# A change to a kernel

A Trainium2 kernel in Tile. Each change is traced through the code before it is run; then its result is given, and at the end why.

## The inputs

From the reference program:

~~~python
D_MODEL = 1024
BATCH = 1
SEQ = 2048
DEPTH = 1
CHUNK = 64
HEAD_DIM = 64
SGU_BLOCK = 128
A_GROUPS = 4
A_WIDTH = A_GROUPS * HEAD_DIM
B_HEADS = 6
B_WIDTH = B_HEADS * HEAD_DIM
DECAY_LORA = 64
AAA_LORA = 64
MV_LORA = 32
C_HEADS = 6
C_WIDTH = C_HEADS * HEAD_DIM
LEFT_CHUNKS = 8
BAND = (LEFT_CHUNKS + 1) * CHUNK
REL_CLIP = 256
MIX_WIDTH = A_WIDTH + B_WIDTH + C_WIDTH
A_COLS = 3 * A_WIDTH
B_SHIFT_COLS = 3 * B_WIDTH + DECAY_LORA + AAA_LORA
B_COLS = B_SHIFT_COLS + B_WIDTH
C_COLS = 4 * C_WIDTH
PROJ_COLS = A_COLS + B_COLS + C_COLS
DEEPNORM_ALPHA = (2 * DEPTH) ** 0.25
DEEPNORM_BETA = (8 * DEPTH) ** -0.25
LN_EPS = 1e-5
GN_EPS = 64e-5
kernel_name = 'hybrid_sgu_rwkv7_chunkattn_deepnorm'
_first_inputs = setup_inputs
_narrow_inputs = setup_inputs
~~~

The reference program's inputs, by name, type and shape:

~~~text
x: float32 [1, 2048, 1024]
c: float32 [1, 1024]
w_ada: float32 [1, 1024, 3072]
b_ada: float32 [1, 3072]
w_in: float32 [1, 1024, 3968]
sgu_ln_g: float32 [1, 256]
sgu_ln_b: float32 [1, 256]
w_spatial: float32 [1, 4, 128, 128]
b_spatial: float32 [1, 4, 128]
mu_shift: float32 [1, 1280]
w_decay0: float32 [1, 384]
w_decay2: float32 [1, 64, 384]
a0: float32 [1, 384]
a2: float32 [1, 64, 384]
k_k: float32 [1, 384]
k_a: float32 [1, 384]
r_k: float32 [1, 6, 64]
lnx_g: float32 [1, 384]
lnx_b: float32 [1, 384]
v0: float32 [0, 384]
v1: float32 [0, 384, 32]
v2: float32 [0, 32, 384]
rel_bias: float32 [1, 6, 513]
w_out: float32 [1, 1024, 1024]
ln_g: float32 [1, 1024]
ln_b: float32 [1, 1024]
~~~

## The kernel

This version passes the check below. Parts that the changes do not touch are left out, as marked.

~~~python
import math
from contextlib import ExitStack
import concourse.bass as bass
import concourse.tile as tile
from concourse import mybir
from concourse._compat import with_exitstack
F32 = mybir.dt.float32
F32R = mybir.dt.float32r
AF = mybir.ActivationFunctionType
ALU = mybir.AluOpType
AX = mybir.AxisListType
T = 2048
D = 1024
KT = 8
U = 512
NU = T // U
HALF = 2
C = 64
NOSYNC = mybir.DependencyInfo(mybir.DependencyClass.NoSync, mybir.DependencyReason.DATA)
NC8 = U // C
NKEY = 640
HPO = 2000
L1, L2, L3 = 1.2, 1.4, 1.6
LQ, LS, LT4, LT1 = 2.6, 1.4, 1.2, 1.0
EHALF = 0.6065306597126334 / 2
ALPHA = 2.0 ** 0.25
G_U, G_V, G_G = 0, 2, 4
G_R, G_K, G_VB, G_LO, G_GB = 6, 9, 12, 15, 16
G_Q, G_KC, G_VC, G_GC = 19, 22, 25, 28
P_C, P_BADA, P_MULO = 0, 8, 32
P_PAIR, N_PAIR = 33, 10
P_SGU = P_PAIR + 3 * N_PAIR
NPV = P_SGU + 4
K_ID, K_CENT, K_ONES, K_MASK, K_WM, K_B2, K_T0 = 0, 128, 256, 384, 512, 640, 642
NCST = 642
@with_exitstack
def kernel_body(
    ctx: ExitStack, tc: tile.TileContext,
    x: bass.AP, wada: bass.AP, win: bass.AP, wout: bass.AP, pv: bass.AP,
    cst: bass.AP, lora: bass.AP, wst: bass.AP, bsb: bass.AP, btab: bass.AP,
    lng: bass.AP, lnb: bass.AP, out: bass.AP,
):
    nc = tc.nc
    PE, V, A, G, SP = nc.tensor, nc.vector, nc.scalar, nc.gpsimd, nc.sync
    pool = ctx.enter_context(tc.tile_pool(name="sb", bufs=1))
    psum = ctx.enter_context(tc.tile_pool(name="ps", bufs=1, space=bass.MemoryType.PSUM))
    dram = ctx.enter_context(tc.tile_pool(name="dr", bufs=1, space=bass.MemoryType.DRAM))
    cnt = [0]
    def sb(shape, tag, bufs=1, dt=F32):
        cnt[0] += 1
        return pool.tile(shape, dt, tag=tag, bufs=bufs, name=f"{tag}_{cnt[0]}")
    def ps(tag, bufs, shape=(128, 512)):
        cnt[0] += 1
        return psum.tile(list(shape), F32, tag=tag, bufs=bufs, name=f"{tag}_{cnt[0]}")
    def pj():
        return ps("pj", 2)
    def at():
        return ps("at", 1)
    def rw():
        return ps("rw", 1)
    def rwp():
        return ps("rwp", 1)
    clk = [0.0]
    last_pe = [None]
    def in_order(ins, t):
        if last_pe[0] is not None:
            tc.add_manual_dep(ins, last_pe[0], NOSYNC, reason="order of the tensor engine")
        last_pe[0] = ins.name
        clk[0] += t
    def mm(o, l, r, start=True, stop=True):
        n = math.prod(r.shape[1:])
        i = PE.matmul(o, l, r, start=start, stop=stop)
        in_order(i.ins, n * (0.000417 if r.dtype == F32R else 0.00167))
    def tr(o, i, idn):
        x = PE.transpose(o, i, idn)
        in_order(x.ins, 0.00084 * i.shape[0])
    def after(t):
        return clk[0] + t
    pvt = sb([128, NPV], "pvt")
    SP.dma_start(pvt, pv)
    kc = sb([128, NCST], "kc")
    SP.dma_start(kc, cst[:, 0:NCST])
    ident = kc[:, K_ID:K_ID + 128]
    cent = kc[:, K_CENT:K_CENT + 128]
    ones_b = kc[:, K_ONES:K_ONES + 128]
# ... lines 86 to 88 left out
    thc = sb([128, 8], "thc")
    A.activation(thc, pvt[:, P_C:P_C + 8], AF.Tanh, scale=0.5)
    sc = sb([128, 8], "sc")
    V.scalar_tensor_tensor(sc, thc, 1.0, pvt[:, P_C:P_C + 8], ALU.add, ALU.mult)
    V.tensor_scalar(sc, sc, 0.5, None, ALU.mult)
    mod = sb([128, 24], "mod")
    ones1 = sb([128, 1], "ones1")
    G.memset(ones1, 1.0)
    def mod_acc(w):
        acc = sb([128, 128], "macc", bufs=2)
        V.tensor_scalar(acc, w[:, 0, :], sc[:, 0:1], None, ALU.mult)
        for k in range(1, KT):
            V.scalar_tensor_tensor(acc, w[:, k, :], sc[:, k:k + 1], acc, ALU.mult, ALU.add)
        return acc
    def mod_col(b, w, on_pe=False, acc=None):
        pm = pj()
        if on_pe:
            for k in range(KT):
                mm(pm[:, 0:1], w[:, k, :], sc[:, k:k + 1], k == 0, k == KT - 1)
        else:
            mm(pm[:, 0:1], acc or mod_acc(w), ones1)
        bias = pvt[:, P_BADA + b:P_BADA + b + 1]
        if b < 8:
            V.tensor_tensor(mod[:, b:b + 1], pm[:, 0:1], bias, ALU.add)
        else:
            V.scalar_tensor_tensor(mod[:, b:b + 1], pm[:, 0:1], 1.0, bias, ALU.add, ALU.add)
    slots = [("wl", 2), ("wl", 2), ("wh", 2), ("wh", 2), ("ns", 1), ("ar", 1), ("bk", 1), ("bt", 1),
             ("sv", 1), ("sav", 1), ("lr", 1), ("lr", 1), ("wl", 2), ("wl", 2), ("wh", 2), ("wh", 2)]
    xq0 = []
    def x_first(k0, n, tag, bufs):
        xq = sb([128, 4, 128 * n], tag, bufs=bufs)
        SP.dma_start(xq, x[0:U, k0 * 128:(k0 + n) * 128].rearrange("(i p) d -> p i d", p=128))
        for j in range(n):
            xq0.append(xq[:, :, j * 128:(j + 1) * 128])
    def h_tile(k, xk, h):
        pt = pj()
        for i in range(4):
            tr(pt[:, i * 128:(i + 1) * 128], xk[:, i, :], ident)
        hi = sb([128, U], f"hh{k}", dt=F32R)
        lo = sb([128, U], f"hl{k}", dt=F32R)
        h32 = sb([128, U], "h32", bufs=2)
        A.activation(h32, pt, AF.Identity, bias=mod[:, k:k + 1], scale=mod[:, 8 + k:9 + k])
        V.tensor_copy(hi, h32)
        V.tensor_tensor(lo, h32, hi.bitcast(F32), ALU.subtract)
        h[0].append(hi)
        h[1].append(lo)
    h0 = ([], [])
    for n in range(16):
        b = (n // 2) + 8 * (n % 2)
        tag, bufs = slots[n]
        if tag != "lr":
            w = sb([128, KT, 128], tag, bufs=bufs)
        elif n == 10:
            w2 = sb([128, 2, KT, 128], tag, bufs=bufs)
            w = w2[:, 0]
        else:
            w = w2[:, 1]
        SP.dma_start(w, wada[b])
        if n in (0, 4):
            x_first(n // 2, 2, "gb", 2)
        elif n in (7, 9, 11, 13):
            x_first((n + 1) // 2, 1, "gate" if n < 10 else "gateb", 2)
        mod_col(b, w, n % 3 == 2)
        if n % 2:
            h_tile(n // 2, xq0[n // 2], h0)
    omu = sb([128, 40], "omu")
    V.tensor_scalar(omu[:, 0:34], pvt[:, P_MULO:P_MULO + 34], -1.0, 1.0, ALU.mult, ALU.add)
    hp = sb([128, 3, 6], "hp")
    for p in range(3):
        b = P_PAIR + p * N_PAIR
        V.tensor_scalar(hp[:, p, 0:1], pvt[:, b + 3:b + 4], 0.5, None, ALU.mult)
        V.tensor_scalar(hp[:, p, 1:2], pvt[:, b + 4:b + 5], 0.5, None, ALU.mult)
        V.tensor_scalar(hp[:, p, 2:3], pvt[:, b + 5:b + 6], 0.5, None, ALU.mult)
        V.tensor_scalar(hp[:, p, 3:4], pvt[:, b + 5:b + 6], -1.0, None, ALU.mult)
        V.tensor_scalar(hp[:, p, 4:5], pvt[:, b + 6:b + 7], 0.5, None, ALU.mult)
        V.tensor_scalar(hp[:, p, 5:6], pvt[:, b + 6:b + 7], -0.5, 1.0, ALU.mult, ALU.add)
    lora_t = sb([128, 384], "lora")
    SP.dma_start(lora_t, lora)
    smask = sb([128, U], "smask")
    G.memset(smask, 1.0)
# ... lines 169 to 174 left out
    kcar = [dram.tile([128, U], F32, tag=f"kcar{p}", name=f"kcar{p}") for p in range(3)]
    vcar = [dram.tile([128, U], F32, tag=f"vcar{p}", name=f"vcar{p}") for p in range(3)]
    ydr = [[dram.tile([128, U], F32, tag=f"y{m}_{u}", name=f"y{m}_{u}") for u in range(NU)] for m in range(KT)]
    done = set()
    held = {}
    def room(tag, bufs):
        return held.get(tag, 0) < bufs
    def take(tag):
        held[tag] = held.get(tag, 0) + 1
    def free(*tags):
        for t in tags:
            held[t] -= 1
    def until(*keys):
        while not all(k in done for k in keys):
            yield None
    def next_h(u):
        h = ([], [])
        xq = []
        def step(k):
            if k % 2 == 0:
                xq[:] = [sb([128, 4, 256], "wr", bufs=2)]
                SP.dma_start(xq[0], x[u * U:(u + 1) * U, k * 128:(k + 2) * 128].rearrange("(i p) d -> p i d", p=128))
            h_tile(k, xq[0][:, :, (k % 2) * 128:(k % 2 + 1) * 128], h)
            if k == KT - 1:
                hcur[:] = [h]
        return step
    hcur = [h0]
    def split_w(src):
        wr = sb([128, KT, 128], "wr", bufs=2)
        SP.dma_start(wr, src)
        wl = sb([128, KT, 128], "wl", bufs=2, dt=F32R)
        wh = sb([128, KT, 128], "wh", bufs=2, dt=F32R)
        G.tensor_scalar(wh, wr, 1.0, 1.0, ALU.mult, ALU.mult)
        G.tensor_tensor(wl, wr, wh.bitcast(F32), ALU.subtract)
        return wh, wl
    def proj(g, evac, key, tag=None, bufs=1, then=None):
        while tag and not room(tag, bufs):
            yield None
        if tag:
            take(tag)
        hh, hl = hcur[0]
        wh, wl = split_w(win[g])
        pt = pj()
        for k in range(KT):
            mm(pt, wh[:, k, :], hh[k], k == 0, False)
            mm(pt, wh[:, k, :], hl[k], False, False)
            mm(pt, wl[:, k, :], hh[k], False, k == KT - 1)
            if then:
                then(k)
            if k < KT - 1:
                yield clk[0]
        got[key] = evac(pt)
        while accs:
            b, acc = accs.pop(0)
            mod_col(b, None, acc=acc)
        ready[key] = after(1.5)
        done.add(key)
        yield clk[0]
    got, ready = {}, {}
    def need(*keys):
        yield from until(*keys)
        yield max(ready[k] for k in keys)
    def mixer(slot, mucol, tag, bufs):
        def ev(pt):
            m = pvt[:, mucol:mucol + 1]
            o = sb([128, U], tag, bufs=bufs)
            A.activation(o, pt, AF.Copy, scale=omu[:, mucol - P_MULO:mucol - P_MULO + 1])
            V.scalar_tensor_tensor(o[:, 1:U], pt[:, 0:U - 1], m, o[:, 1:U], ALU.mult, ALU.add)
            V.scalar_tensor_tensor(o[:, 0:1], lastc[:, slot:slot + 1], m, o[:, 0:1], ALU.mult, ALU.add)
            V.tensor_copy(lastc[:, slot:slot + 1], pt[:, U - 1:U])
            return o
        return ev
    def gater(tag, bufs):
        def ev(pt):
            o = sb([128, U], tag, bufs=bufs)
            A.activation(o, pt, AF.Tanh, scale=0.5)
            V.scalar_tensor_tensor(o, o, 1.0, pt, ALU.add, ALU.mult)
            return o
        return ev
    def copier(tag, bufs, scale=1.0):
        def ev(pt):
            o = sb([128, U], tag, bufs=bufs)
            A.activation(o, pt, AF.Copy, scale=scale)
            return o
        return ev
    def spread(cols, pt, tag, bufs=1):
        big = sb([128, 4, 2, 64], tag, bufs=bufs)
        V.tensor_copy(big, cols.rearrange("p (i h) -> p i h", h=2).unsqueeze(3).to_broadcast([128, 4, 2, 64]))
        for i in range(4):
            tr(pt[:, i * 128:(i + 1) * 128], big[:, i].rearrange("p h d -> p (h d)"), ident)
        return pt
    def store_y(m, u, o):
        SP.dma_start(ydr[m][u], o)
        done.add(("y", m, u))
    HS = [slice(0, 64), slice(64, 128)]
    OS = [slice(64, 128), slice(0, 64)]
    c3 = lambda ap: ap.rearrange("p (c t) -> p c t", t=C)
    def rwkv_prep(p, u, before):
        yield after(1.5)
        yield from need(("lo", u), ("k", p, u), ("r", p, u), ("v", p, u))
        lo, k, r, v = (got[n] for n in (("lo", u), ("k", p, u), ("r", p, u), ("v", p, u)))
        b = P_PAIR + p * N_PAIR
        col = lambda i: pvt[:, b + i:b + i + 1]
# ... lines 278 to 282 left out
        A.activation(thz, pz, AF.Tanh, bias=hcol(0), scale=0.5)
# ... lines 284 to 287 left out
        A.activation(tha, pa, AF.Tanh, bias=hcol(1), scale=0.5)
        V.tensor_scalar(thz, thz, 1.0, None, ALU.add)
        ls = sb([128, U], "rc", bufs=2)
# ... lines 291 to 297 left out
        A.activation(e2, ls, AF.Exp, scale=EHALF)
        sq = sb([128, U], "rc", bufs=2)
        A.activation(sq, k, AF.Square, scale=col(5))
        yield after(3.5)
        pn = rwp()
        for i in range(4):
            mm(pn[:, 2 * i:2 * i + 2], sq[:, i * 128:(i + 1) * 128], bo2)
        rn = sb([128, 8], "rn", bufs=2)
# ... lines 306 to 308 left out
        prn = spread(rn, rwp(), "rd")
# ... lines 310 to 314 left out
        t2 = sb([128, U], "rc", bufs=2)
# ... lines 316 to 319 left out
        gb = sb([128, NC8, 2, C], "gb", bufs=2)
        for c0 in range(0, NC8, 4):
# ... lines 322 to 332 left out
        nd = dram.tile([4, NC8, 32, 32], F32, tag="nd", bufs=2, name=f"nd_{p}_{u}")
        td = dram.tile([32, 32, 32], F32, tag="td", bufs=2, name=f"td_{p}_{u}")
# ... lines 335 to 343 left out
        A.activation(kf, tha, AF.Identity, bias=hcol(5), scale=hcol(4))
# ... lines 345 to 347 left out
        rk = sb([128, U], "rc", bufs=2)
# ... lines 349 to 352 left out
        bon = sb([128, U], "bon", bufs=2)
# ... lines 354 to 360 left out
        p, u, gb, ns, ti, td = (s[n] for n in ("p", "u", "gb", "ns", "ti", "td"))
# ... lines 362 to 403 left out
    def rwkv_late(s):
        bk, ar, gb, v = s["bk"], s["ar"], s["gb"], s["v"]
        lr = sb([128, NC8, 2, 2, C], "lr")
        def lr_part(h, c0):
            A.copy(lr[HS[h], c0:c0 + 4, h], ar[HS[h], c0:c0 + 4])
        lr_part(0, 0)
        lr_part(1, 0)
        for c0 in range(0, NC8, 4):
# ... lines 412 to 424 left out
        for h in range(2):
            q = HS[h]
            yield after(1.6)
            lr_part(h, 4)
            pt = rwp()
            for c in range(NC8):
                tr(pt[:, c * C:(c + 1) * C], bk[q, c].rearrange("p s t -> p (s t)"), ident[q, q])
            if h == 0:
                A.copy(bt[:, 0].rearrange("p c t -> p (c t)"), pt)
            else:
                A.copy(bt[0:64, 1].rearrange("p c t -> p (c t)"), pt[64:128])
                A.copy(bt[64:128, 1].rearrange("p c t -> p (c t)"), pt[0:64])
        sv = sb([128, 2, NC8, C], "sv")
        sav = sb([128, 2, NC8, C], "sav")
        yield after(1.3)
        pv_ps = rwp()
        for i in range(4):
            mm(pv_ps[:, i * 128:(i + 1) * 128], v[:, i * 128:(i + 1) * 128], cent)
        pv4 = pv_ps.rearrange("p (i h d) -> p i h d", i=4, h=2)
        for h in range(2):
            o = OS[h]
            for e in range(2):
                A.copy(sv[o, h].rearrange("p (i e) d -> p i e d", e=2)[:, :, e, :], pv4[64 * e:64 * e + 64, :, h, :])
            G.tensor_copy(sav[o, h], sv[o, h])
        free("bv_in")
        s.update(lr=lr, bt=bt, sv=sv, sav=sav, late=after(1.5))
    def rwkv_chain(s):
        p, lr, bt, sv, sav, tt, pend = (s[n] for n in ("p", "lr", "bt", "sv", "sav", "tt", "pend"))
        gb = s["gb"]
        yield max(s["at"], s["late"])
        for h in range(2):
            V.tensor_copy(sv[HS[h], h, 0, :], state[p][HS[h]])
        yield after(1.0)
        py = rw()
        s["py"] = py
        for c in range(NC8):
            pr1 = ps("rc", 1)
            sp = sb([128, C], "sp", bufs=2)
            for h in range(2):
                q = HS[h]
                mm(pr1[q, 0:64], lr[:, c, h, 0, :], sv[:, h, c, :])
                A.activation(sp[q], sv[q, h, c, :], AF.Copy, scale=pend[q, c:c + 1])
            rhs = sb([128, C], "rhs", bufs=2)
            V.tensor_copy(rhs, pr1[:, 0:64])
            yield after(L1)
            for h in range(2):
                mm(pr1[HS[h], 64:128], tt[HS[h], c, :], rhs[HS[h]])
            for h in range(2):
                V.tensor_copy(sav[HS[h], h, c, :], pr1[HS[h], 64:128])
            yield after(L2)
            for h in range(2):
                mm(pr1[HS[h], 128:192], bt[:, h, c, :], sav[:, h, c, :])
            for h in range(2):
                q = HS[h]
                dst = sv[q, h, c + 1, :] if c + 1 < NC8 else state[p][q]
                V.scalar_tensor_tensor(dst, pr1[q, 128:192], pend[q, c:c + 1], sp[q], ALU.mult, ALU.add)
            for h in range(2):
                q = HS[h]
                mm(py[q, c * C:(c + 1) * C], sv[:, h, c, :], lr[:, c, h, 1, :], True, False)
                mm(py[q, c * C:(c + 1) * C], sav[q, h, c, :], gb[q, c, 1, :], False, True)
            yield after(L3)
    def rwkv_post(s):
        p, u, py, bon = (s[n] for n in ("p", "u", "py", "bon"))
        yield from need(("gb", p, u))
        gs = got["gb", p, u]
        b = P_PAIR + p * N_PAIR
        col = lambda i: pvt[:, b + i:b + i + 1]
        yg = sb([128, U], "pg")
        A.activation(yg, py, AF.Copy, scale=col(8))
        sq = sb([128, U], "pq")
        A.activation(sq, py, AF.Square)
        yield after(3.0)
        pn = rw()
        for i in range(4):
            mm(pn[:, 2 * i:2 * i + 2], sq[:, i * 128:(i + 1) * 128], bo2)
        rn = sb([128, 8], "rn2", bufs=2)
        rsq(rn, pn[:, 0:8], 1.0 / 64, 64e-5)
        yield after(5.0)
        prn = spread(rn, rw(), "pq")
        V.tensor_tensor(yg, yg, prn, ALU.mult)
        V.scalar_tensor_tensor(yg, yg, col(9), bon, ALU.add, ALU.add)
        V.scalar_tensor_tensor(gs, yg, 0.5, gs, ALU.mult, ALU.mult)
        store_y(2 + p, u, gs)
        free("gateb")
    half_m = sb([128, 8], "half_m")
    G.memset(half_m, -0.5)
    def rsq(o, src, mul, eps):
        V.tensor_scalar(o, src, mul, eps, ALU.mult, ALU.add)
        G.tensor_tensor(o, o, half_m[:, 0:o.shape[1]], ALU.pow)
    def attn_unit(p, u):
        keys = [(n, p, u) for n in ("ck", "cv", "cq", "cg")]
        bias = []
        for hh in range(2):
            bias.append(sb([128, NKEY], "bias", bufs=2))
            SP.dma_start(bias[hh], btab[2 * p + hh])
        yield from need(*keys)
        k, v, q, gs = (got[n] for n in keys)
        pt = at()
        for i in range(4):
            tr(pt[:, i * 128:(i + 1) * 128], v[:, i * 128:(i + 1) * 128], ident)
        vt = sb([128, 4, 128], "vt", bufs=3)
        A.copy(vt.rearrange("p i d -> p (i d)"), pt)
        kp = None
        if u > 0:
            kp = sb([128, U], "ck_in", bufs=3), sb([128, 4, 128], "vt", bufs=3)
            SP.dma_start(kp[0], kcar[p])
            SP.dma_start(kp[1].rearrange("p i d -> p (i d)"), vcar[p])
        if u < NU - 1:
            SP.dma_start(kcar[p], k)
            SP.dma_start(vcar[p], vt.rearrange("p i d -> p (i d)"))
        rs = sb([128, 8], "rs", bufs=2)
        def blocks(i):
            b = [(kp, j) for j in range(i, 4)] if u > 0 else []
            return b + [((k, vt), j) for j in range(0, i + 1)]
        def scores(i, h):
            bl = blocks(i)
            nb = len(bl)
            off = 128 * (5 - nb)
            qq = slice(64 * h, 64 * h + 64)
            s = ps("sc", 1, (128, NKEY))
            n = 0
            while n < nb:
                src, j = bl[n]
                m = 1
                while n + m < nb and bl[n + m][0][0] is src[0] and (n + m) < 4:
                    m += 1
                if n >= 4:
                    m = nb - n
                mm(s[:, n * 128:(n + m) * 128], q[qq, i * 128:(i + 1) * 128], src[0][qq, j * 128:(j + m) * 128])
                n += m
            pe = sb([128, NKEY], "pexp", bufs=2)
            nm = sb([128, 2], "nm", bufs=4)
            V.tensor_tensor_reduce(pe[:, 0:nb * 128], s[:, 0:nb * 128], bias[h][:, off:NKEY], -1.0, 3e38,
                                   ALU.add, ALU.min, nm[:, 0:1])
            A.activation(pe[:, 0:nb * 128], pe[:, 0:nb * 128], AF.Exp, bias=nm[:, 0:1], scale=-1.0,
                         accum_out=rs[:, 2 * i + h:2 * i + h + 1])
            return pe
        yield after(0.5)
        steps = [(i, h) for i in range(4) for h in range(2)]
        pe, t_pe = scores(0, 0), after(LQ)
        pts = []
        for n, (i, h) in enumerate(steps):
            bl = blocks(i)
            nb = len(bl)
            yield after(LS)
            if n < 7:
                nxt, t_nxt = scores(*steps[n + 1]), after(LQ)
            yield t_pe
            pT = sb([128, 5, 128], "pT", bufs=2)
            for n0 in range(0, nb, 4):
                m = min(4, nb - n0)
                if n0:
                    yield after(LT4)
                pt = at()
                for b in range(m):
                    tr(pt[:, b * 128:(b + 1) * 128], pe[:, (n0 + b) * 128:(n0 + b + 1) * 128], ident)
                dst = pT[:, n0:n0 + m, :].rearrange("p n q -> p (n q)")
                if m == 4:
                    A.copy(dst, pt[:, 0:m * 128])
                else:
                    V.tensor_copy(dst, pt[:, 0:m * 128])
            pts.append(pT)
            pe, t_pe = nxt, t_nxt
            if h == 0:
                continue
            yield after(LT1)
            po = at()
            for b in range(nb):
                src, j = bl[b]
                for hh in range(2):
                    mm(po[64 * hh:64 * hh + 64, 0:128], src[1][:, j, 64 * hh:64 * hh + 64], pts[hh][:, b, :], b == 0, b == nb - 1)
            pts = []
            gi = gs[:, i * 128:(i + 1) * 128]
            V.scalar_tensor_tensor(gi, po[:, 0:128], 0.5, gi, ALU.mult, ALU.mult)
        ri = sb([128, 8], "ri", bufs=2)
        V.reciprocal(ri, rs)
        yield after(1.5)
        pri = spread(ri, at(), "tmp", 2)
        V.tensor_tensor(gs, gs, pri, ALU.mult)
        store_y(5 + p, u, gs)
        free("ck_in", "cv_in", "cq_in", "gate")
    def sgu_unit(j, u):
        keys = [(n, j, u) for n in ("av", "au", "ag")]
        yield from need(*keys)
        v, uu_t, gs = (got[n] for n in keys)
        pt = at()
        for i in range(4):
            mm(pt[:, i * 128:(i + 1) * 128], v[:, i * 128:(i + 1) * 128], cent)
        sq = sb([128, U], "tmp", bufs=2)
        A.activation(sq, pt, AF.Square)
        rn = sb([128, 8], "rna", bufs=2)
        V.tensor_reduce(rn, sq.rearrange("p (n d) -> p n d", d=64), AX.X, ALU.add)
        rsq(rn, rn, 1.0 / 64, 1e-5)
        vn = sb([128, 4, 2, 64], "tmp", bufs=2)
        V.tensor_tensor(vn.rearrange("p i g d -> p (i g) d"), pt.rearrange("p (n d) -> p n d", d=64),
                        rn.unsqueeze(2).to_broadcast([128, 8, 64]), ALU.mult)
        yield after(7.0)
        pt = at()
        for i in range(4):
            for g in range(2):
                mm(pt[64 * g:64 * g + 64, i * 128:(i + 1) * 128], vn[:, i, g, :], wsm[:, 2 * j + g, :])
        s = sb([128, U], "tmp", bufs=2)
        V.scalar_tensor_tensor(s.rearrange("p (i t) -> p i t", i=4), pt.rearrange("p (i t) -> p i t", i=4),
                               pvt[:, P_SGU + j:P_SGU + j + 1],
                               bst[:, j, :].unsqueeze(1).to_broadcast([128, 4, 128]), ALU.mult, ALU.add)
        G.tensor_tensor(s, s, uu_t, ALU.mult)
# ... lines 631 to 649 left out
    def gate_cols(b0):
        for b in (b0, b0 + 1):
            w = sb([128, KT, 128], "wr", bufs=2)
            SP.dma_start(w, wada[b])
            acc = mod_acc(w)
            accs.append((b, acc))
# ... lines 656 to 660 left out
            def lo_ev(pt):
                lo = mixer(0, P_MULO, "lo", 2)(pt)
                A.activation(lo[0:64], lo[0:64], AF.Tanh)
                return lo
# ... lines 665 to 685 left out
    ORDER = [["B0", "C0", "B1", "C1", "A0", "B2", "C2", "A1"]] * 3 + [["B0", "C0", "B1", "C1", "B2", "A0", "C2", "A1"]]
    uorder = [(int(w[1]), u) for u in range(NU) for w in ORDER[u] if w[0] == "B"]
    def prepare():
        for n, (p, u) in enumerate(uorder):
            if n > 1:
                yield from until(("post",) + uorder[n - 2])
            yield from rwkv_prep(p, u, uorder[n - 1] if n else None)
            if n:
                yield from until(("chain",) + uorder[n - 1])
            yield from rwkv_late(unit[p, u])
            done.add(("late", p, u))
    def solves():
        for p, u in uorder:
            yield from until(("sent", p, u))
            yield from rwkv_solve(unit[p, u])
            done.add(("solved", p, u))
    def chains():
        for p, u in uorder:
            yield from until(("late", p, u), ("solved", p, u))
            yield from rwkv_chain(unit[p, u])
            done.add(("chain", p, u))
            yield from rwkv_post(unit[p, u])
            done.add(("post", p, u))
    def mixers():
        for u in range(NU):
            for w in ORDER[u]:
                if w[0] == "C":
                    yield from attn_unit(int(w[1]), u)
                elif w[0] == "A":
                    yield from sgu_unit(int(w[1]), u)
        done.add("mixed")
# ... lines 717 to 742 left out
    def split_out(n, k2, homes):
        wr = sb([128, 2, U], "wr", bufs=2)
        SP.dma_start(wr, wout[:, k2:k2 + 2, n * 512:(n + 1) * 512])
        for k in (k2, k2 + 1):
            hi, lw = homes[2 * k], homes[2 * k + 1]
            A.copy(hi, wr[:, k - k2, :])
            (V if k % 2 else G).tensor_tensor(lw, wr[:, k - k2, :], hi.bitcast(F32), ALU.subtract)
            wo[n, k] = hi, lw
    g1 = []
    def early_out():
        yield from until(("late",) + uorder[-1], ("solved",) + uorder[-1])
        g1.append(sb([128, D], "ns"))
        for n0 in range(2):
# ... lines 756 to 762 left out
        homes = []
        for tag, bufs in (("bk", 1), ("gb", 2)):
            t = sb([128, 2, U], tag, bufs=bufs, dt=F32R)
            homes += [t[:, 0], t[:, 1]]
        for tag, bufs in (("bk_in", 2), ("br_in", 2), ("bv_in", 2), ("rc", 2), ("ra", 1), ("rb", 1), ("rd", 1), ("e1", 1)):
            homes += [sb([128, U], tag, bufs=bufs, dt=F32R) for _ in range(bufs)]
        for k2 in range(0, KT, 2):
# ... lines 770 to 772 left out
    def outputs():
        yield from projections()
        homes = []
        for k in range(KT):
            homes += [sb([128, U], f"hh{k}", dt=F32R), sb([128, U], f"hl{k}", dt=F32R)]
        yield from until("wo1")
        for k2 in range(0, KT, 2):
            split_out(0, k2, homes)
        lng_t, lnb_t = [], []
        open_t = []
        def matmuls(t, order):
            u, i = t // 4, t % 4
            yield from until(*[("y", m, u) for m in range(KT)])
            yr = sb([128, KT, 128], "wr", bufs=2)
            for k in range(KT):
                SP.dma_start(yr[:, k, :], ydr[k][u][:, i * 128:(i + 1) * 128])
            yh = sb([128, KT, 128], "wh", bufs=2, dt=F32R)
            yl = sb([128, KT, 128], "wl", bufs=2, dt=F32R)
            V.tensor_copy(yh, yr)
            V.tensor_tensor(yl, yr, yh.bitcast(F32), ALU.subtract)
            if t < 2:
                xt = [sb([128, 512], "lo" if t else "h32", bufs=2) for _ in range(2)]
            else:
                xt = [sb([128, 512], tag, bufs=3) for tag in ("ck_in", "vt")]
            stt = sb([128, 2, 6], "bns", bufs=2)
            row = slice(t * 128, (t + 1) * 128)
            for n in range(2):
                SP.dma_start(xt[n], x[row, n * 512:(n + 1) * 512])
            open_t.append((row, xt, stt))
            yield clk[0]
            for n in order:
                cs = slice(n * 512, (n + 1) * 512)
                pt = pj()
                for k in range(KT):
                    woh, wol = wo[n, k]
                    mm(pt, yh[:, k, :], woh, k == 0, False)
                    mm(pt, yh[:, k, :], wol, False, False)
                    mm(pt, yl[:, k, :], woh, False, k == KT - 1)
                    yield clk[0]
                V.tensor_tensor(pt, pt, g1[0][:, cs], ALU.mult)
                V.scalar_tensor_tensor(xt[n], xt[n], ALPHA, pt, ALU.mult, ALU.add)
                V.bn_stats(stt[:, n, :], xt[n])
        def finish():
            row, xt, stt = open_t.pop(0)
            mv = sb([128, 2], "mv", bufs=2)
            V.bn_aggr(mv, stt.rearrange("p a b -> p (a b)"))
            rstd = sb([128, 2], "rstd", bufs=2)
            rsq(rstd[:, 0:1], mv[:, 1:2], 1.0, 1e-5)
            V.scalar_tensor_tensor(rstd[:, 1:2], mv[:, 0:1], -1.0, rstd[:, 0:1], ALU.mult, ALU.mult)
            for n in range(2):
                cs = slice(n * 512, (n + 1) * 512)
                A.activation(xt[n], xt[n], AF.Identity, bias=rstd[:, 1:2], scale=rstd[:, 0:1])
                V.tensor_tensor(xt[n], xt[n], lng_t[n], ALU.mult)
                G.tensor_tensor(xt[n], xt[n], lnb_t[0][:, cs], ALU.add)
                SP.dma_start(out[row, cs], xt[n])
        for t in range(T // 128):
            yield from matmuls(t, (1, 0))
            if t == 1:
                yield from until("mixed")
                lnb_t.append(sb([128, D], "ar"))
                SP.dma_start(lnb_t[0], lnb.partition_broadcast(128))
                for n in range(2):
                    lng_t.append(sb([128, 512], "cq_in", bufs=2))
                    SP.dma_start(lng_t[n], lng[n * 512:(n + 1) * 512].partition_broadcast(128))
                finish()
            if t:
                finish()
    drive([(chains(), 3 * HPO), (solves(), 2 * HPO), (prepare(), HPO), (mixers(), 0), (early_out(), 0), (outputs(), 0)])
def _layout(inp):
    import numpy as np
    f = lambda n: np.asarray(inp[n])
    x = f("x")[0]
    wada = np.ascontiguousarray(f("w_ada")[0].reshape(8, 128, 24, 128).transpose(2, 1, 0, 3))
    win = np.ascontiguousarray(f("w_in")[0].reshape(8, 128, 31, 128).transpose(2, 1, 0, 3))
    wout = np.ascontiguousarray(f("w_out")[0].reshape(8, 128, 1024).transpose(1, 0, 2))
    pv = np.zeros((128, NPV), np.float32)
    pv[:, P_C:P_C + 8] = f("c")[0].reshape(8, 128).T
    pv[:, P_BADA:P_BADA + 24] = f("b_ada")[0].reshape(24, 128).T
    mu = f("mu_shift")[0]
    pv[:, P_MULO] = mu[1152:1280]
    for p in range(3):
        s = slice(128 * p, 128 * p + 128)
        cols = [mu[0:384][s], mu[384:768][s], mu[768:1152][s]]
        cols += [f(n)[0].reshape(-1)[s] for n in ("w_decay0", "a0", "k_k", "k_a", "r_k", "lnx_g", "lnx_b")]
        for i, cc in enumerate(cols):
            pv[:, P_PAIR + p * N_PAIR + i] = cc
    for j in range(2):
        s = slice(128 * j, 128 * j + 128)
        pv[:, P_SGU + j] = f("sgu_ln_g")[0][s]
        pv[:, P_SGU + 2 + j] = f("sgu_ln_b")[0][s]
    cst = np.zeros((128, NCST + 256), np.float32)
    i = np.arange(128)
    same = (i[:, None] // 64) == (i[None, :] // 64)
    cst[:, K_ID:K_ID + 128] = np.eye(128)
    cst[:, K_CENT:K_CENT + 128] = np.eye(128) - same / 64.0
    cst[:, K_ONES:K_ONES + 128] = same
    sidx, tidx = i[:, None] % 64, np.arange(64)[None, :]
    cst[:, K_MASK:K_MASK + 64] = sidx < tidx
    cst[:, K_MASK + 64:K_MASK + 128] = sidx <= tidx
    cst[:, K_WM:K_WM + 128] = i[:, None] <= i[None, :]
    t0 = np.zeros((128, 8, 32), np.float32)
    for pp in range(128):
        for j in range(8):
            t0[pp, j, (pp // 32) * 8 + j] = 1.0
    cst[:, K_T0:K_T0 + 256] = t0.reshape(128, 256)
    cst[:64, K_B2] = 1.0
    cst[64:, K_B2 + 1] = 1.0
    lora = np.concatenate([f("w_decay2")[0], f("a2")[0]], axis=0)
    wst = np.ascontiguousarray(f("w_spatial")[0].transpose(2, 0, 1))
    bsb = np.ascontiguousarray(np.repeat(f("b_spatial")[0], 64, axis=0).reshape(2, 128, 128).transpose(1, 0, 2))
    qi, ki = np.arange(128)[:, None], np.arange(640)[None, :]
    idx = np.clip(qi + 512 - ki, -256, 256) + 256
    dead = ((qi < 64) & (ki >= 576)) | ((qi >= 64) & (ki < 64))
    btab = np.ascontiguousarray(np.where(dead[None], np.float32(-1e30), f("rel_bias")[0][:, idx]))
    return dict(x=x, wada=wada, win=win, wout=wout, pv=pv, cst=cst, lora=lora, wst=wst, bsb=bsb, btab=btab,
                lng=f("ln_g")[0], lnb=f("ln_b")[0])
_INS = ["x", "wada", "win", "wout", "pv", "cst", "lora", "wst", "bsb", "btab", "lng", "lnb"]
def kernel(**inputs):
    import numpy as _np
    import concourse.bacc as _bacc
    import concourse.tile as _tile
    from concourse.bass_utils import run_bass_kernel_spmd as _run
    nc = _bacc.Bacc("TRN2", target_bir_lowering=False, num_devices=1)
    laid = _layout(inputs)
    arrays, args = {}, []
    for name in _INS:
        a = _np.ascontiguousarray(laid[name])
        arrays[f"in_{name}_dram"] = a
        args.append(nc.dram_tensor(f"in_{name}_dram", a.shape, mybir.dt.from_np(a.dtype), kind="ExternalInput").ap())
    args.append(nc.dram_tensor("out_0_dram", (T, D), F32, kind="ExternalOutput").ap())
    with _tile.TileContext(nc, schedule_with_timeline_sim=True) as tc:
        kernel_body(tc, *args)
    r = _run(nc, [arrays], core_ids=[0])
    return r.results[0]["out_0_dram"].reshape(1, T, D)
~~~

## The check

Each version is built for the chip and then run in the instruction-level simulator with its race detector on. The run must end, and the outputs must be finite and agree with the reference within bounds. A version can fail by a data race, a semaphore race, a deadlock, NaN or inf, wrong values, a read of memory that it has not written, or a refusal by the build. The simulator fills memory that was never written with NaN and refuses most reads of bytes that still belong to an earlier tile. Tile gives a tile its slot at its first write; tiles of one tag take their slots in the order in which the code first writes them, while other ready work may be reordered; a deadlock over slots is found when the kernel is built. The race detector takes semaphore waits and drains, with what follows from them, as order. Queue order serves between TensorE's matmuls and transposes, except in the row-tile case below; on another engine it does not order a compute instruction's write after an earlier compute instruction's read, whatever the distance. It also counts as data races, when nothing orders them, two engines on one PSUM bank and 32-partition quadrant, reads included; two matmuls from different row tiles of one tiling mode into one bank and quadrant; and two Pool instructions in which different Q7 cores both read or both write the same 16 partitions, the cores being counted from each operand's start partition. A wait on an engine's compute instruction covers its earlier compute instructions. Most reads of SBUF or PSUM bytes last written under another tensor's name are refused, padding included.

## Change 1, to the kernel above

~~~diff
--- before.py
+++ after.py
@@ -19,9 +19,10 @@
 NOSYNC = mybir.DependencyInfo(mybir.DependencyClass.NoSync, mybir.DependencyReason.DATA)
 NC8 = U // C
 NKEY = 640
+SYNC = mybir.DependencyInfo(mybir.DependencyClass.Sync, mybir.DependencyReason.DATA)
 HPO = 2000
 L1, L2, L3 = 1.2, 1.4, 1.6
-LQ, LS, LT4, LT1 = 2.6, 1.4, 1.2, 1.0
+LQ, LZ, LT4, LT1 = 2.6, 1.4, 1.2, 1.0
 EHALF = 0.6065306597126334 / 2
 ALPHA = 2.0 ** 0.25
 G_U, G_V, G_G = 0, 2, 4
@@ -36,7 +37,7 @@
 @with_exitstack
 def kernel_body(
     ctx: ExitStack, tc: tile.TileContext,
-    x: bass.AP, wada: bass.AP, win: bass.AP, wout: bass.AP, pv: bass.AP,
+    x: bass.AP, xt: bass.AP, wada: bass.AP, win: bass.AP, wout: bass.AP, pv: bass.AP,
     cst: bass.AP, lora: bass.AP, wst: bass.AP, bsb: bass.AP, btab: bass.AP,
     lng: bass.AP, lnb: bass.AP, out: bass.AP,
 ):
@@ -56,8 +57,6 @@
         return ps("pj", 2)
     def at():
         return ps("at", 1)
-    def rw():
-        return ps("rw", 1)
     def rwp():
         return ps("rwp", 1)
     clk = [0.0]
@@ -71,6 +70,7 @@
         n = math.prod(r.shape[1:])
         i = PE.matmul(o, l, r, start=start, stop=stop)
         in_order(i.ins, n * (0.000417 if r.dtype == F32R else 0.00167))
+        return i.ins
     def tr(o, i, idn):
         x = PE.transpose(o, i, idn)
         in_order(x.ins, 0.00084 * i.shape[0])
@@ -114,20 +114,12 @@
             V.scalar_tensor_tensor(mod[:, b:b + 1], pm[:, 0:1], 1.0, bias, ALU.add, ALU.add)
     slots = [("wl", 2), ("wl", 2), ("wh", 2), ("wh", 2), ("ns", 1), ("ar", 1), ("bk", 1), ("bt", 1),
              ("sv", 1), ("sav", 1), ("lr", 1), ("lr", 1), ("wl", 2), ("wl", 2), ("wh", 2), ("wh", 2)]
-    xq0 = []
-    def x_first(k0, n, tag, bufs):
-        xq = sb([128, 4, 128 * n], tag, bufs=bufs)
-        SP.dma_start(xq, x[0:U, k0 * 128:(k0 + n) * 128].rearrange("(i p) d -> p i d", p=128))
-        for j in range(n):
-            xq0.append(xq[:, :, j * 128:(j + 1) * 128])
-    def h_tile(k, xk, h):
-        pt = pj()
-        for i in range(4):
-            tr(pt[:, i * 128:(i + 1) * 128], xk[:, i, :], ident)
+    def h_tile(k, u, h):
+        h32 = sb([128, U], "h32", bufs=2)
+        SP.dma_start(h32, xt[k * 128:(k + 1) * 128, u * U:(u + 1) * U])
         hi = sb([128, U], f"hh{k}", dt=F32R)
         lo = sb([128, U], f"hl{k}", dt=F32R)
-        h32 = sb([128, U], "h32", bufs=2)
-        A.activation(h32, pt, AF.Identity, bias=mod[:, k:k + 1], scale=mod[:, 8 + k:9 + k])
+        A.activation(h32, h32, AF.Identity, bias=mod[:, k:k + 1], scale=mod[:, 8 + k:9 + k])
         V.tensor_copy(hi, h32)
         V.tensor_tensor(lo, h32, hi.bitcast(F32), ALU.subtract)
         h[0].append(hi)
@@ -144,13 +136,9 @@
         else:
             w = w2[:, 1]
         SP.dma_start(w, wada[b])
-        if n in (0, 4):
-            x_first(n // 2, 2, "gb", 2)
-        elif n in (7, 9, 11, 13):
-            x_first((n + 1) // 2, 1, "gate" if n < 10 else "gateb", 2)
         mod_col(b, w, n % 3 == 2)
         if n % 2:
-            h_tile(n // 2, xq0[n // 2], h0)
+            h_tile(n // 2, 0, h0)
     omu = sb([128, 40], "omu")
     V.tensor_scalar(omu[:, 0:34], pvt[:, P_MULO:P_MULO + 34], -1.0, 1.0, ALU.mult, ALU.add)
     hp = sb([128, 3, 6], "hp")
@@ -189,12 +177,8 @@
             yield None
     def next_h(u):
         h = ([], [])
-        xq = []
         def step(k):
-            if k % 2 == 0:
-                xq[:] = [sb([128, 4, 256], "wr", bufs=2)]
-                SP.dma_start(xq[0], x[u * U:(u + 1) * U, k * 128:(k + 2) * 128].rearrange("(i p) d -> p i d", p=128))
-            h_tile(k, xq[0][:, :, (k % 2) * 128:(k % 2 + 1) * 128], h)
+            h_tile(k, u, h)
             if k == KT - 1:
                 hcur[:] = [h]
         return step
@@ -455,10 +439,26 @@
         for h in range(2):
             V.tensor_copy(sv[HS[h], h, 0, :], state[p][HS[h]])
         yield after(1.0)
-        py = rw()
-        s["py"] = py
+        b = P_PAIR + p * N_PAIR
+        yg = sb([128, U], "pg")
+        sq = sb([128, U], "pq")
+        def outputs(c, pr1):
+            for h in range(2):
+                q = HS[h]
+                o = pr1[q, 256 + (c % 4) * C:256 + (c % 4 + 1) * C]
+                mm(o, sv[:, h, c, :], lr[:, c, h, 1, :], True, False)
+                mm(o, sav[q, h, c, :], gb[q, c, 1, :], False, True)
+            if c % 4 == 3:
+                cs = slice((c - 3) * C, (c + 1) * C)
+                A.activation(yg[:, cs], pr1[:, 256:512], AF.Copy, scale=pvt[:, b + 8:b + 9])
+                A.activation(sq[:, cs], pr1[:, 256:512], AF.Square)
         for c in range(NC8):
-            pr1 = ps("rc", 1)
+            if c:
+                outputs(c - 1, pr1)
+                if c % 4 == 0:
+                    yield after(L3)
+            if c % 4 == 0:
+                pr1 = ps("rc", 1)
             sp = sb([128, C], "sp", bufs=2)
             for h in range(2):
                 q = HS[h]
@@ -478,29 +478,23 @@
                 q = HS[h]
                 dst = sv[q, h, c + 1, :] if c + 1 < NC8 else state[p][q]
                 V.scalar_tensor_tensor(dst, pr1[q, 128:192], pend[q, c:c + 1], sp[q], ALU.mult, ALU.add)
-            for h in range(2):
-                q = HS[h]
-                mm(py[q, c * C:(c + 1) * C], sv[:, h, c, :], lr[:, c, h, 1, :], True, False)
-                mm(py[q, c * C:(c + 1) * C], sav[q, h, c, :], gb[q, c, 1, :], False, True)
             yield after(L3)
+        outputs(NC8 - 1, pr1)
+        s.update(yg=yg, sq=sq)
     def rwkv_post(s):
-        p, u, py, bon = (s[n] for n in ("p", "u", "py", "bon"))
+        p, u, yg, sq, bon = (s[n] for n in ("p", "u", "yg", "sq", "bon"))
         yield from need(("gb", p, u))
         gs = got["gb", p, u]
         b = P_PAIR + p * N_PAIR
         col = lambda i: pvt[:, b + i:b + i + 1]
-        yg = sb([128, U], "pg")
-        A.activation(yg, py, AF.Copy, scale=col(8))
-        sq = sb([128, U], "pq")
-        A.activation(sq, py, AF.Square)
         yield after(3.0)
-        pn = rw()
+        pn = rwp()
         for i in range(4):
             mm(pn[:, 2 * i:2 * i + 2], sq[:, i * 128:(i + 1) * 128], bo2)
         rn = sb([128, 8], "rn2", bufs=2)
         rsq(rn, pn[:, 0:8], 1.0 / 64, 64e-5)
         yield after(5.0)
-        prn = spread(rn, rw(), "pq")
+        prn = spread(rn, rwp(), "pq")
         V.tensor_tensor(yg, yg, prn, ALU.mult)
         V.scalar_tensor_tensor(yg, yg, col(9), bon, ALU.add, ALU.add)
         V.scalar_tensor_tensor(gs, yg, 0.5, gs, ALU.mult, ALU.mult)
@@ -536,64 +530,84 @@
         def blocks(i):
             b = [(kp, j) for j in range(i, 4)] if u > 0 else []
             return b + [((k, vt), j) for j in range(0, i + 1)]
-        def scores(i, h):
+        def scores(i, late=None):
             bl = blocks(i)
             nb = len(bl)
+            s = late[0] if late else ps("sc", 1, (128, 1536))
+            seg = ([], [])
+            for h in range(2):
+                base = 0 if not h else 1536 - nb * 128
+                cut = 4 if not h else nb - 4
+                n = 0
+                while n < nb:
+                    m = 1
+                    while n + m < nb and bl[n + m][0][0] is bl[n][0][0] and n + m != cut:
+                        m += 1
+                    if (h == 0 and n == 4) == bool(late):
+                        seg[h].append((h, base + n * 128, n, m))
+                    n += m
+            a0, a1 = seg
+            order = [z for pair in zip(a0, a1) for z in pair] + a0[len(a1):] + a1[len(a0):]
+            if late:
+                order = a0
+            for h, c0, n, m in order:
+                qq = slice(64 * h, 64 * h + 64)
+                src, j = bl[n]
+                ins = mm(s[:, c0:c0 + m * 128], q[qq, i * 128:(i + 1) * 128], src[0][qq, j * 128:(j + m) * 128])
+                if late:
+                    tc.add_manual_dep(ins, late[1], SYNC, reason="one bank, two row tiles")
+            return s
+        def softmax(i, h, s):
+            nb = len(blocks(i))
             off = 128 * (5 - nb)
-            qq = slice(64 * h, 64 * h + 64)
-            s = ps("sc", 1, (128, NKEY))
-            n = 0
-            while n < nb:
-                src, j = bl[n]
-                m = 1
-                while n + m < nb and bl[n + m][0][0] is src[0] and (n + m) < 4:
-                    m += 1
-                if n >= 4:
-                    m = nb - n
-                mm(s[:, n * 128:(n + m) * 128], q[qq, i * 128:(i + 1) * 128], src[0][qq, j * 128:(j + m) * 128])
-                n += m
+            c0 = 0 if not h else 1536 - nb * 128
             pe = sb([128, NKEY], "pexp", bufs=2)
             nm = sb([128, 2], "nm", bufs=4)
-            V.tensor_tensor_reduce(pe[:, 0:nb * 128], s[:, 0:nb * 128], bias[h][:, off:NKEY], -1.0, 3e38,
-                                   ALU.add, ALU.min, nm[:, 0:1])
+            ins = V.tensor_tensor_reduce(pe[:, 0:nb * 128], s[:, c0:c0 + nb * 128], bias[h][:, off:NKEY], -1.0, 3e38,
+                                         ALU.add, ALU.min, nm[:, 0:1])
             A.activation(pe[:, 0:nb * 128], pe[:, 0:nb * 128], AF.Exp, bias=nm[:, 0:1], scale=-1.0,
                          accum_out=rs[:, 2 * i + h:2 * i + h + 1])
-            return pe
+            return pe, ins.ins.name
+        def both(i, s):
+            pe1, ins = softmax(i, 1, s)
+            if len(blocks(i)) == 5:
+                yield after(LZ)
+                scores(i, (s, ins))
+            pe0, _ = softmax(i, 0, s)
+            return [pe0, pe1]
         yield after(0.5)
-        steps = [(i, h) for i in range(4) for h in range(2)]
-        pe, t_pe = scores(0, 0), after(LQ)
-        pts = []
-        for n, (i, h) in enumerate(steps):
+        s = scores(0)
+        pe = yield from both(0, s)
+        t_pe = after(LQ)
+        for i in range(4):
             bl = blocks(i)
             nb = len(bl)
-            yield after(LS)
-            if n < 7:
-                nxt, t_nxt = scores(*steps[n + 1]), after(LQ)
             yield t_pe
-            pT = sb([128, 5, 128], "pT", bufs=2)
-            for n0 in range(0, nb, 4):
-                m = min(4, nb - n0)
-                if n0:
-                    yield after(LT4)
+            if i < 3:
+                s = scores(i + 1)
+            pT = sb([128, 2, 5, 128], "pT")
+            for h in (1, 0):
                 pt = at()
+                m = min(4, nb)
                 for b in range(m):
-                    tr(pt[:, b * 128:(b + 1) * 128], pe[:, (n0 + b) * 128:(n0 + b + 1) * 128], ident)
-                dst = pT[:, n0:n0 + m, :].rearrange("p n q -> p (n q)")
-                if m == 4:
-                    A.copy(dst, pt[:, 0:m * 128])
-                else:
-                    V.tensor_copy(dst, pt[:, 0:m * 128])
-            pts.append(pT)
-            pe, t_pe = nxt, t_nxt
-            if h == 0:
-                continue
-            yield after(LT1)
+                    tr(pt[:, b * 128:(b + 1) * 128], pe[h][:, b * 128:(b + 1) * 128], ident)
+                A.copy(pT[:, h, 0:m, :].rearrange("p n q -> p (n q)"), pt[:, 0:m * 128])
+                yield after(LT4)
+            if nb == 5:
+                pt = at()
+                for h in range(2):
+                    tr(pt[:, h * 128:(h + 1) * 128], pe[h][:, 512:640], ident)
+                V.tensor_copy(pT[:, :, 4, :], pt[:, 0:256].rearrange("p (h q) -> p h q", h=2))
+            if i < 3:
+                pe = yield from both(i + 1, s)
+                t_pe = after(LQ)
+            else:
+                yield after(LT1)
             po = at()
             for b in range(nb):
                 src, j = bl[b]
-                for hh in range(2):
-                    mm(po[64 * hh:64 * hh + 64, 0:128], src[1][:, j, 64 * hh:64 * hh + 64], pts[hh][:, b, :], b == 0, b == nb - 1)
-            pts = []
+                for h in range(2):
+                    mm(po[64 * h:64 * h + 64, 0:128], src[1][:, j, 64 * h:64 * h + 64], pT[:, h, b, :], b == 0, b == nb - 1)
             gi = gs[:, i * 128:(i + 1) * 128]
             V.scalar_tensor_tensor(gi, po[:, 0:128], 0.5, gi, ALU.mult, ALU.mult)
         ri = sb([128, 8], "ri", bufs=2)
@@ -791,14 +805,14 @@
             V.tensor_copy(yh, yr)
             V.tensor_tensor(yl, yr, yh.bitcast(F32), ALU.subtract)
             if t < 2:
-                xt = [sb([128, 512], "lo" if t else "h32", bufs=2) for _ in range(2)]
+                xr = [sb([128, 512], "lo" if t else "h32", bufs=2) for _ in range(2)]
             else:
-                xt = [sb([128, 512], tag, bufs=3) for tag in ("ck_in", "vt")]
+                xr = [sb([128, 512], tag, bufs=3) for tag in ("ck_in", "vt")]
             stt = sb([128, 2, 6], "bns", bufs=2)
             row = slice(t * 128, (t + 1) * 128)
             for n in range(2):
-                SP.dma_start(xt[n], x[row, n * 512:(n + 1) * 512])
-            open_t.append((row, xt, stt))
+                SP.dma_start(xr[n], x[row, n * 512:(n + 1) * 512])
+            open_t.append((row, xr, stt))
             yield clk[0]
             for n in order:
                 cs = slice(n * 512, (n + 1) * 512)
@@ -810,10 +824,10 @@
                     mm(pt, yl[:, k, :], woh, False, k == KT - 1)
                     yield clk[0]
                 V.tensor_tensor(pt, pt, g1[0][:, cs], ALU.mult)
-                V.scalar_tensor_tensor(xt[n], xt[n], ALPHA, pt, ALU.mult, ALU.add)
-                V.bn_stats(stt[:, n, :], xt[n])
+                V.scalar_tensor_tensor(xr[n], xr[n], ALPHA, pt, ALU.mult, ALU.add)
+                V.bn_stats(stt[:, n, :], xr[n])
         def finish():
-            row, xt, stt = open_t.pop(0)
+            row, xr, stt = open_t.pop(0)
             mv = sb([128, 2], "mv", bufs=2)
             V.bn_aggr(mv, stt.rearrange("p a b -> p (a b)"))
             rstd = sb([128, 2], "rstd", bufs=2)
@@ -821,10 +835,10 @@
             V.scalar_tensor_tensor(rstd[:, 1:2], mv[:, 0:1], -1.0, rstd[:, 0:1], ALU.mult, ALU.mult)
             for n in range(2):
                 cs = slice(n * 512, (n + 1) * 512)
-                A.activation(xt[n], xt[n], AF.Identity, bias=rstd[:, 1:2], scale=rstd[:, 0:1])
-                V.tensor_tensor(xt[n], xt[n], lng_t[n], ALU.mult)
-                G.tensor_tensor(xt[n], xt[n], lnb_t[0][:, cs], ALU.add)
-                SP.dma_start(out[row, cs], xt[n])
+                A.activation(xr[n], xr[n], AF.Identity, bias=rstd[:, 1:2], scale=rstd[:, 0:1])
+                V.tensor_tensor(xr[n], xr[n], lng_t[n], ALU.mult)
+                G.tensor_tensor(xr[n], xr[n], lnb_t[0][:, cs], ALU.add)
+                SP.dma_start(out[row, cs], xr[n])
         for t in range(T // 128):
             yield from matmuls(t, (1, 0))
             if t == 1:
@@ -884,9 +898,9 @@
     idx = np.clip(qi + 512 - ki, -256, 256) + 256
     dead = ((qi < 64) & (ki >= 576)) | ((qi >= 64) & (ki < 64))
     btab = np.ascontiguousarray(np.where(dead[None], np.float32(-1e30), f("rel_bias")[0][:, idx]))
-    return dict(x=x, wada=wada, win=win, wout=wout, pv=pv, cst=cst, lora=lora, wst=wst, bsb=bsb, btab=btab,
+    return dict(x=x, xt=np.ascontiguousarray(x.T), wada=wada, win=win, wout=wout, pv=pv, cst=cst, lora=lora, wst=wst, bsb=bsb, btab=btab,
                 lng=f("ln_g")[0], lnb=f("ln_b")[0])
-_INS = ["x", "wada", "win", "wout", "pv", "cst", "lora", "wst", "bsb", "btab", "lng", "lnb"]
+_INS = ["x", "xt", "wada", "win", "wout", "pv", "cst", "lora", "wst", "bsb", "btab", "lng", "lnb"]
 def kernel(**inputs):
     import numpy as _np
     import concourse.bacc as _bacc
~~~

### Trace

1. The hunks in order.
- Constants: `SYNC` added, `LS` renamed `LZ`.
- Signature, `_layout`, `_INS`: new input `xt`, x transposed, shape [1024, 2048].
- `rw()` removed: PSUM tag "rw" goes. `mm` returns the instruction.
- `h_tile`: DMA from `xt` into "h32", activation in place, no "pj" transposes. `x_first` and the "wr" load in `next_h` go.
- `rwkv_chain`: one "rc" tile per 4 chunks; y outputs in its columns 256:512; `yg` ("pg") and `sq` ("pq") written here.
- `rwkv_post`: `rw()` becomes `rwp()`, shared with `prepare`.
- `attn_unit`: "sc" becomes (128, 1536) for both heads; late matmul with a manual Sync edge; "pT" one buffer [128, 2, 5, 128].
- `outputs`: rename of `xt` to `xr`.

2. PSUM count. Before: pj 2, at 1, rw 1, rwp 1, rc 1, sc 640 × 4 = 2560 B, 2 banks; total 8. After: rw gone, sc 1536 × 4 = 6144 B, 3 banks; total 8. It fits. SBUF: "pT" was 2 × 2560 B and is 1 × 5120 B per partition; "pg" and "pq" keep their sizes.

3. `h_tile`. For k = 7, u = 3 the slice is rows 896:1024, columns 1536:2048, in bounds. It holds feature on partitions and token on the free axis, which the transposes produced before. `xt` follows `x` in both `_INS` and the signature. `SP.dma_start(h32, ...)` fills all 512 columns before the activation reads them. Is the third "h32" load able to block the SP queue? It needs the VectorE readers of the tile two back, whose `mod` columns come from `wada` loads issued earlier. No cycle forms.

4. `scores`, u = 0. nb = 1..4, one source, so `n == 4` never occurs.
- i = 0: h0 at columns 0:128 (bank 0); h1 base 1408, cut −3, columns 1408:1536 (bank 2).
- i = 3: h0 0:512; h1 base 1024, cut 0, m grows to 4, columns 1024:1536.
The row tiles `qq` 0:64 and 64:128 land in banks 0 and 2. `softmax` reads exactly `c0:c0 + nb * 128`, all written.

5. `scores`, u > 0. nb = (4 − i) + (i + 1) = 5; h1 base 896, cut 1.
- i = 0: h0 n=0, m=4 (kp), 0:512; n=4 deferred. h1 n=0 at 896:1024 (bank 1); n=1, m=3 at 1024:1408; n=4 at 1408:1536.
- i = 1: h0 n=0, m=3; n=3, m=1; h1 n=0; n=1, m=2; n=3, m=2 at 1280:1536.
- i = 3: h0 n=0, m=1; n=1, m=3; h1 n=0; n=1, m=4 at 1024:1536.
No segment crosses a bank, and j + m ≤ 4 throughout. Every matmul has start and stop, so cleared bits lose nothing. In the first pass h0 writes only bank 0.

6. The late matmul writes h0 block 4 at 512:640, in bank 1, which h1's row tile also wrote at 896:1024. The Trainium skill, page "PSUM — Partial Sum Buffer", says different row tiles may not use one bank at once. Is the pair ordered? The h1 reduce reads 896:1536, so it follows h1's matmul by a semaphore. `tc.add_manual_dep(ins, late[1], SYNC, ...)` puts the late matmul after that reduce, with the same argument order as `in_order`. The filter `(h == 0 and n == 4) == bool(late)` leaves one segment in `a0`. The h0 reduce then reads 0:640, complete. The next "sc" tile is first written after both reduces release the slot.

7. "pexp" (2 slots), "pT" (1), "at" (1). In trip i the order is `scores(i + 1)`, transposes of `pe[1]` and `pe[0]`, block-4 transposes, `both(i + 1, s)`, then `po`. New `pe1` takes the slot of one of the two old `pexp` tiles, whose transposes come earlier in the tensor order. The late matmul depends on the reduce, which depends on those transposes: all earlier. `pT(i + 1)` follows the `po` matmuls of trip i. With nb < 5, `po` reads b < nb = m, written by the `A.copy`; with nb = 5, slot 4 is written by the `V.tensor_copy`, h-major as transposed. `rs` columns 0..7 all receive an `accum_out`. An "at" tile is never left open across a yield without its reader already written.

8. Chain values. `outputs(c - 1, pr1)` runs before the reallocation, so c = 4 sends chunk 3 to the old tile at 448:512 and evacuates `cs` = 0:256. The final `outputs(7, pr1)` evacuates 256:512. Each group's start and stop matmuls are adjacent per h. A later `first_mm` in that bank clears bits only, so finished y columns survive. `sv[:, h, c - 1]`, `sav` and `gb` are final by then. Nothing reads columns 192:256.

9. Chain bank hazards. One bank now serves four chunks. Tile orders two different engines on one bank; two TensorE writes get queue order only. Which matmuls share a quadrant with different rows?
- Partitions HS[h] receive full-row matmuls (`lr`, `bt`, `sv[:, h]`) and 64-row matmuls from rows HS[h] only (`tt[HS[h]]`, `sav[q, ...]`).
- h0's 64-row tile writes quadrants 0–1 and h1's writes quadrants 2–3.
The check counts row tiles of one tiling mode in one bank and quadrant, and no such pair exists. The ScalarE copies at c % 4 == 3 follow the VectorE read of 128:192 through bank tracking, and the next tile follows release.

10. "rwp" shared by `rwkv_post` and `prepare`. A cycle can form when one user's tile is held open across a yield while the other's matmuls enter the fixed tensor order, with the reader depending on later tensor work.
- Post: `pn` is read by `rsq` before `yield after(5.0)`; `prn` is read on the next line.
- `rwkv_late`: `pt` and `pv_ps` are copied out with no yield between.
- `rwkv_prep`: the readers of `pz`, `pa`, `pn` and `prn` lie partly in lines left out, as does `rwkv_solve`; no guess is made.
Even an open tile would only delay the next first write, provided its ScalarE or VectorE reader needs nothing later.

11. "pg" and "pq", one slot each. `sq` is first written at c = 4 of the chain and read by post's four matmuls; `spread(..., "pq")` writes `big` after them. The next unit's `sq` follows `big`'s transposes, and its `yg` follows the last VectorE read, because `chains()` runs chain and post in turn. Both halves of `yg` and `sq` are written before post reads them.

12. The rename in `outputs` is consistent. The "h32" tiles at t = 0 follow the last `h_tile`, since `yield from projections()` comes first; its body is left out.

13. Weighing. No certain fault shows in the printed lines. The riskiest new access is the late h0 matmul into bank 1 of "sc", closed by the `SYNC` edge on the h1 reduce. Next come a slot cycle on the shared "rwp" through unprinted lines, and a row-tile pairing in the merged "rc" bank. The forecast is a pass.

Verdict before the run: it passes the check (chance of passing: 66 in 100).

### Result

The version passed the check.

## Why change 1 passed

A near version failed with a data race:

~~~text
PsumBankConflict: PSUM bank conflict (core 0): PE WRITE(sc_694_3841) and the earlier PE WRITE(sc_694_3841) both use PSUM bank 5, partitions 0-31, and nothing orders them: the earlier instruction is PE instruction #1798 and engine PE is only synchronized with PE instructions through #1768. PSUM collision: two Tensor Engine matmuls from different row tiles (stationary operands at SBUF partitions 64 and 0, tiling mode 64x128) write the same PSUM bank quadrant (partitions 0-127 and 0-127) without ordering. The PE array runs different row tiles of one tiling mode concurrently; on trn2 this is NRT error 1004 (PSUM_COLLISION) at 4 or more fp32 columns per matmul and silently wrong sums at 1-2 colum [cut]
~~~

From that version to this one (the hunks that bear on the fault; 2 others are left out):

~~~diff
--- before.py
+++ after.py
@@ -20,7 +20,8 @@
 NC8 = U // C
 NKEY = 640
+SYNC = mybir.DependencyInfo(mybir.DependencyClass.Sync, mybir.DependencyReason.DATA)
 HPO = 2000
 L1, L2, L3 = 1.2, 1.4, 1.6
-LQ, LS, LT4, LT1 = 2.6, 1.4, 1.2, 1.0
+LQ, LZ, LT4, LT1 = 2.6, 1.4, 1.2, 1.0
 EHALF = 0.6065306597126334 / 2
 ALPHA = 2.0 ** 0.25
@@ -70,4 +71,5 @@
         i = PE.matmul(o, l, r, start=start, stop=stop)
         in_order(i.ins, n * (0.000417 if r.dtype == F32R else 0.00167))
+        return i.ins
     def tr(o, i, idn):
         x = PE.transpose(o, i, idn)
@@ -529,28 +531,30 @@
             b = [(kp, j) for j in range(i, 4)] if u > 0 else []
             return b + [((k, vt), j) for j in range(0, i + 1)]
-        def scores(i):
+        def scores(i, late=None):
             bl = blocks(i)
             nb = len(bl)
-            s = ps("sc", 1, (128, 1536))
+            s = late[0] if late else ps("sc", 1, (128, 1536))
             seg = ([], [])
             for h in range(2):
                 base = 0 if not h else 1536 - nb * 128
-                cuts = [4] if not h else [nb - 4]
+                cut = 4 if not h else nb - 4
                 n = 0
                 while n < nb:
                     m = 1
-                    while n + m < nb and bl[n + m][0][0] is bl[n][0][0] and n + m not in cuts:
+                    while n + m < nb and bl[n + m][0][0] is bl[n][0][0] and n + m != cut:
                         m += 1
-                    seg[h].append((h, base + n * 128, n, m))
+                    if (h == 0 and n == 4) == bool(late):
+                        seg[h].append((h, base + n * 128, n, m))
                     n += m
             a0, a1 = seg
-            if nb == 5:
-                order = [a0[0], a1[0]] + a0[1:-1] + a1[1:-1] + [a0[-1], a1[-1]]
-            else:
-                order = [z for pair in zip(a0, a1) for z in pair]
+            order = [z for pair in zip(a0, a1) for z in pair] + a0[len(a1):] + a1[len(a0):]
+            if late:
+                order = a0
             for h, c0, n, m in order:
                 qq = slice(64 * h, 64 * h + 64)
                 src, j = bl[n]
-                mm(s[:, c0:c0 + m * 128], q[qq, i * 128:(i + 1) * 128], src[0][qq, j * 128:(j + m) * 128])
+                ins = mm(s[:, c0:c0 + m * 128], q[qq, i * 128:(i + 1) * 128], src[0][qq, j * 128:(j + m) * 128])
+                if late:
+                    tc.add_manual_dep(ins, late[1], SYNC, reason="one bank, two row tiles")
             return s
         def softmax(i, h, s):
@@ -560,12 +564,19 @@
             pe = sb([128, NKEY], "pexp", bufs=2)
             nm = sb([128, 2], "nm", bufs=4)
-            V.tensor_tensor_reduce(pe[:, 0:nb * 128], s[:, c0:c0 + nb * 128], bias[h][:, off:NKEY], -1.0, 3e38,
-                                   ALU.add, ALU.min, nm[:, 0:1])
+            ins = V.tensor_tensor_reduce(pe[:, 0:nb * 128], s[:, c0:c0 + nb * 128], bias[h][:, off:NKEY], -1.0, 3e38,
+                                         ALU.add, ALU.min, nm[:, 0:1])
             A.activation(pe[:, 0:nb * 128], pe[:, 0:nb * 128], AF.Exp, bias=nm[:, 0:1], scale=-1.0,
                          accum_out=rs[:, 2 * i + h:2 * i + h + 1])
-            return pe
+            return pe, ins.ins.name
+        def both(i, s):
+            pe1, ins = softmax(i, 1, s)
+            if len(blocks(i)) == 5:
+                yield after(LZ)
+                scores(i, (s, ins))
+            pe0, _ = softmax(i, 0, s)
+            return [pe0, pe1]
         yield after(0.5)
         s = scores(0)
-        pe = [softmax(0, h, s) for h in range(2)]
+        pe = yield from both(0, s)
         t_pe = after(LQ)
         for i in range(4):
@@ -594,7 +600,8 @@
                 V.tensor_copy(pT[:, :, 4, :], pt[:, 0:256].rearrange("p (h q) -> p h q", h=2))
             if i < 3:
-                nxt += [softmax(i + 1, h, s) for h in range(len(nxt), 2)]
-                pe, t_pe = nxt, after(LQ)
-            yield after(LT1)
+                pe = yield from both(i + 1, s)
+                t_pe = after(LQ)
+            else:
+                yield after(LT1)
             po = at()
             for b in range(nb):
~~~

The weak place is the shared "sc" tile when `nb` is 5. It spans three banks of 512 columns. Head 1 starts at 1536 − 640 = 896, so its first block (896:1024) shares the middle bank with head 0's fifth block (512:640). Their stationary operands `q[qq, ...]` start at partitions 64 and 0.

The rule comes from the message, and the Trainium skill, page "PSUM — Partial Sum Buffer", agrees: matmuls from different row tiles of one tiling mode may not write one bank and quadrant unordered. Queue order does not serve for them.

The near version issued both blocks in one run, `[a0[0], a1[0]] + ... + [a0[-1], a1[-1]]`. The message names two writes to `sc_694_3841` in bank 5, from partitions 64 and 0. These are `a1[0]` and `a0[-1]`, the only cross-head pair that shares a bank within one "sc" tile.

Here `(h == 0 and n == 4) == bool(late)` holds that block back, and `both` runs head 1's reduce first. That reduce reads 896:1536, so it waits for head 1's matmuls. `tc.add_manual_dep(ins, late[1], SYNC, ...)` then makes the late matmul wait for the reduce. Tile's same-bank tracking between engines may give that wait too; the deferral without the edge is not run. Before the change, each "sc" tile held one head. The simulator pass settles nothing about the chip.

The trace in hindsight. Step 6 decided it: it found the two row tiles in the middle bank of "sc" and the chain through head 1's reduce, with the columns from step 5. It credited the `SYNC` edge alone, which no run isolates.

Step 10 rested on left-out lines of `rwkv_prep`, `rwkv_late` and `rwkv_solve`. Step 12 rested on `projections`, which is not printed. "No cycle forms" in step 3 was argued only for the start-up loads, not for the later ones through `next_h`. The bank total in step 2 assumed no PSUM tag in unprinted lines. The pass settles, for the build and the simulator, the doubts over a slot cycle on "rwp" and a row-tile pair in the merged "rc" bank.

To carry over. When matmuls whose stationary operands start at different partitions are packed into one multi-bank PSUM tile, map every output range to its bank for each block count. Where two row tiles of one tiling mode share a bank and quadrant, find a semaphore wait or an explicit drain between them, since TensorE queue order does not order them.
